# A change to a kernel

A Trainium2 kernel in Tile for eight cores. Each change is traced through the code before it is run; then its result is given, and at the end why.

## The inputs

From the reference program:

~~~python
D_MODEL = 1024
BATCH = 1
SEQ = 256
DEPTH = 2
N_EVEN = (DEPTH + 1) // 2
N_ODD = DEPTH // 2
A_QK_DIM = 64
A_V_DIM = 2 * A_QK_DIM
A_WIDTH = D_MODEL // 2
A_HEADS = A_WIDTH // A_V_DIM
ROPE_DIM = A_QK_DIM // 4
ROPE_THETA = 500000.0
Q_BLOCK = 128
B_WIDTH = D_MODEL // 2
B_HEADS = 8
B_HEAD_DIM = B_WIDTH // B_HEADS
CONV_WIDTH = 4
LRU_C = 8.0
IN_WIDTH = 3 * A_WIDTH + 2 * B_WIDTH
POOL_WINDOWS = (2, 4, 8, 16)
POOL_GROUPS = len(POOL_WINDOWS)
POOL_GROUP_DIM = D_MODEL // POOL_GROUPS
FFN_DIM = 2816
N_EXPERTS = 8
TOP_K = 2
EXPERT_DIM = 3584
NORM_EPS = 1e-6
SUBLN_EPS = 1e-5
kernel_name = "hybrid_diffattn_rglru_pool_moe"
~~~

The reference program's inputs, by name, type and shape, before any split over the cores:

~~~text
x: bfloat16 [1, 256, 1024]
ln_mix_even: bfloat16 [1, 1024]
w_in_even: bfloat16 [1, 1024, 2560]
lam_q1: bfloat16 [1, 64]
lam_k1: bfloat16 [1, 64]
lam_q2: bfloat16 [1, 64]
lam_k2: bfloat16 [1, 64]
subln_g: bfloat16 [1, 128]
conv_w: bfloat16 [1, 4, 512]
conv_b: bfloat16 [1, 512]
rg_wa: bfloat16 [1, 8, 64, 64]
rg_ba: bfloat16 [1, 8, 64]
rg_wx: bfloat16 [1, 8, 64, 64]
rg_bx: bfloat16 [1, 8, 64]
rg_lam: bfloat16 [1, 512]
w_out_even: bfloat16 [1, 1024, 1024]
ln_ffn_even: bfloat16 [1, 1024]
ffn_wg: bfloat16 [1, 1024, 2816]
ffn_wu: bfloat16 [1, 1024, 2816]
ffn_wd: bfloat16 [1, 2816, 1024]
ln_mix_odd: bfloat16 [1, 1024]
pool_w: bfloat16 [1, 4, 256, 256]
pool_scale: bfloat16 [1, 1024]
ln_ffn_odd: bfloat16 [1, 1024]
router_w: bfloat16 [1, 1024, 8]
moe_wg: bfloat16 [1, 8, 1024, 3584]
moe_wu: bfloat16 [1, 8, 1024, 3584]
moe_wd: bfloat16 [1, 8, 3584, 1024]
final_g: bfloat16 [1024]
~~~

## The kernel

This version passes the check below. Parts that the changes do not touch are left out, as marked.

~~~python
import ml_dtypes
import numpy as np
from concourse import bass, mybir
BF = mybir.dt.bfloat16
F16 = mybir.dt.float16
F32 = mybir.dt.float32
U32 = mybir.dt.uint32
ACTF = mybir.ActivationFunctionType
ALU = mybir.AluOpType
AXX = mybir.AxisListType.X
GROUPS = [list(range(8))]
ALLAX = ("core_a", "core_b", "hbm")
EPS = 1e-6
NS = 88
NO = 256 - NS
HO = NO // 2
DEPTH = 4
def input_shard_spec():
    return {
        "conv_w": (None, None, ALLAX),
        "conv_b": (None, ALLAX),
        "rg_wa": (None, ALLAX, None, None),
# ... lines 23 to 25 left out
        "rg_lam": (None, ALLAX),
        "w_out_even": (None, None, ALLAX),
        "ffn_wg": (None, None, ALLAX),
        "ffn_wu": (None, None, ALLAX),
# ... lines 30 to 58 left out
def kernel(tc, ins, outs):
# ... lines 60 to 69 left out
    SYNC = mybir.DependencyInfo(mybir.DependencyClass.Sync, mybir.DependencyReason.DATA)
    NOSYNC = mybir.DependencyInfo(mybir.DependencyClass.NoSync, mybir.DependencyReason.DATA)
    bulk = []
    def bulk_dma(o, i):
        d = nc.sync.dma_start(out=o, in_=i)
        if len(bulk) >= DEPTH:
            tc.add_manual_dep(d.ins, bulk[-DEPTH].ins.name, SYNC, reason="bulk depth")
        bulk.append(d)
        return d
    const = tc.sbuf_pool(name="const", bufs=1)
    moe = tc.sbuf_pool(name="moe", bufs=1)
    ps = tc.psum_pool(name="ps", bufs=8)
    with const as cp, moe as mp, ps as pp:
        def bank(shape, dt=F32, name="b"):
            return pp.tile(shape, dt, name=name, tag="ps")
        def warm(src, n):
            w = bank([128] + list(src.shape[1:]), F32, "warm")
            for _ in range(n):
                nc.tensor.matmul(w[:], onesm[:], src, start=True, stop=True)
        ta = cp.tile([128, 384], BF, name="ta")
        ident = ta[:, 0:128]
        ident16 = ta[:, 128:256].bitcast(F16)
        upper = ta[:, 256:384]
        iota = cp.tile([128, 256], BF, name="iota")
        vb = cp.tile([128, 32], F32, name="vb")
        onesm = cp.tile([128, 128], BF, name="onesm")
        ones1 = cp.tile([128, 128], BF, name="ones1")
        pw = cp.tile([128, 4, 2, 256], BF, name="pw")
        pw16 = pw[:].bitcast(F16)
        rwf = cp.tile([128, 8, 8], F32, name="rwf")
        cf = cp.tile([128, 4, 32], F16, name="cf")
        h3T = cp.tile([128, 8, 32], F32, name="h3T")
        gateh = cp.tile([32, 8, 1], F32, name="gateh")
        wcol = cp.tile([128, 2, 1], F32, name="wcol")
        hA = cp.tile([128, 2, 1024], F16, name="hA")
        wc = mp.tile([128, 7, 2, 8, 512], BF, name="mw")
        epst = cp.tile([128, 2], F32, name="epst")
        nc.vector.memset(epst[:, 0:1], EPS)
        nc.vector.memset(epst[:, 1:2], 1e-5)
        lnt = cp.tile([128, 8], F32, name="lnt")
        nc.scalar.preload_act_table_set("natural_log_exp_and_others")
        def rsqrt(o, i, tmp, e=0):
            n = i.shape[0]
            nc.scalar.activation(tmp, i, ACTF.Ln, bias=epst[0:n, e : e + 1])
            nc.scalar.activation(o, tmp, ACTF.Exp, scale=-0.5)
        G_LFE, G_LMO, G_LFO, G_FIN = 0, 8, 16, 24
        early = tc.sbuf_pool(name="early", bufs=1)
        with early as ep:
            x = ep.tile([128, 2, 1024], BF, name="x", tag="S4b")
            xv = ins["x"][0].rearrange("(a p) d -> p a d", p=128)
            rows0 = ep.tile([8, 128], BF, name="rows0")
            rowsA = ep.tile([7, 128], BF, name="rowsA")
            rowsC = ep.tile([3, 128], BF, name="rowsC")
            rowsB = ep.tile([32, 128], BF, name="rowsB")
            prow = ep.tile([1, 1024], BF, name="prow", tag="S5")
            nc.vector.memset(onesm[:], 1.0 / 1024.0)
            ji = ep.tile([128, 384], mybir.dt.int32, name="ji", tag="S4")
            nc.gpsimd.iota(ji[:], [[1, 384]], base=-128, channel_multiplier=-1)
            jm = ep.tile([128, 384], BF, name="jm")
            nc.vector.tensor_copy(jm[:], ji[:])
            nc.vector.tensor_scalar(ident, jm[:, 128:256], 0.0, None, ALU.is_equal)
            nc.vector.tensor_scalar(ident16, jm[:, 128:256], 0.0, None, ALU.is_equal)
            nc.vector.memset(rowsA[:], 0.0)
            kcs = ep.tile([128, 2, 256], F16, name="kcs", tag="U1")
            qcs = ep.tile([128, 2, 128], F16, name="qcs")
            nc.vector.memset(kcs[:, 0, :], 1.0)
            nc.vector.memset(kcs[:, 1, :], 0.0)
            nc.vector.memset(qcs[:, 0, :], 0.125)
            nc.vector.memset(qcs[:, 1, :], 0.0)
            nc.vector.memset(ones1[:], 1.0)
            win = ep.tile([128, 4, 8, 128], BF, name="win", tag="S8")
            wv_ = ins["w_in_even"][0].rearrange("(k p) f -> p k f", p=128)
            nc.sync.dma_start(out=x[:, 0, :], in_=xv[:, 0, :])
            nc.scalar.dma_start(out=x[:, 1, :], in_=xv[:, 1, :])
            nc.scalar.dma_start(out=rows0[:], in_=ins["ln_mix_even"][0].rearrange("(k p) -> k p", p=128))
            nc.sync.dma_start(out=win[:, 3, :, 0:64], in_=wv_[:, :, bass.ds(pid * 64 + 1536, 64)])
            nc.sync.dma_start(out=win[:, 3, :, 64:128], in_=wv_[:, :, bass.ds(pid * 64 + 2048, 64)])
            nc.sync.dma_start(out=win[:, 1], in_=wv_[:, :, bass.ds(h128 + 512, 128)])
            wax = ep.tile([64, 128], BF, name="wax")
            for p0 in (0, 64):
                nc.scalar.dma_start(out=kcs[p0 : p0 + 16].rearrange("p s t -> p (s t)"), in_=tk_d[:, :].bitcast(F16))
            nc.sync.dma_start(out=wax[:, 0:64], in_=ins["rg_wa"][0, 0])
            nc.sync.dma_start(out=wax[:, 64:128], in_=ins["rg_wx"][0, 0])
            nc.sync.dma_start(out=win[:, 0], in_=wv_[:, :, bass.ds(h128, 128)])
            nc.sync.dma_start(out=win[:, 2], in_=wv_[:, :, bass.ds(h128 + 1024, 128)])
            rot16 = ep.tile([128, 128], F16, name="rot16")
            nc.vector.memset(rot16[:], 0.0)
            woa = ep.tile([128, 4, 128], BF, name="woa")
            wor = ep.tile([128, 4, 128], BF, name="wor", tag="t1", bufs=2)
            nc.sync.dma_start(out=woa[:], in_=ins["w_out_even"][0, 0:512, :].rearrange("(h p) f -> p h f", p=128))
            nc.sync.dma_start(out=wor[:], in_=ins["w_out_even"][0, 512:1024, :].rearrange("(p j) f -> p j f", j=4))
            for p0 in (0, 64):
                nc.sync.dma_start(out=qcs[p0 : p0 + 16].rearrange("p s t -> p (s t)"), in_=tq_d[:, bass.ds(b128 * 2, 256)].bitcast(F16))
            for p0 in (0, 64):
                nc.sync.dma_start(out=rot16[p0 : p0 + 16, p0 : p0 + 16], in_=rot_d[0:16, 0:16].bitcast(F16))
            mk = ep.tile([128, 256], BF, name="mk")
            nc.vector.tensor_scalar(mk[:], jm[:, bass.ds(128 - b128, 256)], 0.0, -1e30, ALU.is_gt, ALU.mult)
            nc.vector.tensor_scalar(upper, jm[:, 128:256], 0.0, None, ALU.is_gt)
            jr = ep.tile([128, 256], mybir.dt.int32, name="jr", tag="R1")
            nc.gpsimd.dma_start(out=rowsA[0:4, 0:64], in_=ins["conv_w"][0])
            nc.gpsimd.dma_start(out=rowsA[4:5, 0:64], in_=ins["conv_b"][:, :])
            nc.gpsimd.dma_start(out=rowsA[5:6, 0:64], in_=ins["rg_lam"][:, :])
            nc.gpsimd.dma_start(out=rowsA[6:7, 0:64], in_=ins["rg_ba"][0])
            nc.gpsimd.dma_start(out=rowsA[6:7, 64:128], in_=ins["rg_bx"][0])
            nc.gpsimd.dma_start(out=rowsC[0:1, 0:64], in_=ins["lam_q1"][:, :])
            nc.gpsimd.dma_start(out=rowsC[0:1, 64:128], in_=ins["lam_q2"][:, :])
            nc.gpsimd.dma_start(out=rowsC[1:2, 0:64], in_=ins["lam_k1"][:, :])
            nc.gpsimd.dma_start(out=rowsC[1:2, 64:128], in_=ins["lam_k2"][:, :])
            nc.gpsimd.dma_start(out=rowsC[2:3, :], in_=ins["subln_g"][:, :])
            nc.gpsimd.dma_start(out=rowsB[0:8, :], in_=ins["ln_ffn_even"][0].rearrange("(k p) -> k p", p=128))
            nc.gpsimd.dma_start(out=rowsB[8:16, :], in_=ins["ln_mix_odd"][0].rearrange("(k p) -> k p", p=128))
            nc.gpsimd.dma_start(out=rowsB[16:24, :], in_=ins["ln_ffn_odd"][0].rearrange("(k p) -> k p", p=128))
            nc.gpsimd.dma_start(out=rowsB[24:32, :], in_=ins["final_g"][:].rearrange("(k p) -> k p", p=128))
            nc.gpsimd.dma_start(out=prow[:], in_=ins["pool_scale"][:, :])
            rwr = ep.tile([8, 1024], BF, name="rwr")
            nc.gpsimd.dma_start(out=rwr[:], in_=ins["router_w"][0].rearrange("(k p) e -> k (p e)", p=128))
            cfr = ep.tile([1, 128], F16, name="cfr")
            nc.gpsimd.dma_start(out=cfr[:], in_=cf_d[:, bass.ds(pid * 128, 128)].bitcast(F16))
            nc.gpsimd.iota(jr[:], [[1, 256]], base=0, channel_multiplier=0)
            nc.gpsimd.tensor_copy(iota[:], jr[:])
            wgu = ep.tile([128, 8, 704], BF, name="wgu", tag="S11")
            wgu16 = wgu[:].bitcast(F16)
            for hh in range(2):
                for s, nm in enumerate(("ffn_wg", "ffn_wu")):
                    bulk_dma(wgu[:, hh * 4 : hh * 4 + 4, s * 352 : (s + 1) * 352],
                             ins[nm][0, hh * 512 : hh * 512 + 512, :].rearrange("(k p) f -> p k f", p=128))
            bulk_dma(pw[:], ins["pool_w"][0].rearrange("g (i p) f -> p g i f", p=128))
            wdn = ep.tile([128, 3, 1024], BF, name="wdn")
            bulk_dma(wdn[:, 0:2, :], ins["ffn_wd"][0, 0:256, :].rearrange("(k p) f -> p k f", p=128))
            bulk_dma(wdn[0:96, 2, :], ins["ffn_wd"][0, 256:352, :])
            mg = ins["moe_wg"][0, 0].rearrange("(k p) f -> p k f", p=128)
            mu = ins["moe_wu"][0, 0].rearrange("(k p) f -> p k f", p=128)
            md = ins["moe_wd"][0, 0].rearrange("(j p) f -> p j f", p=128)
            for j in range(7):
                for s, src in ((0, mg), (1, mu)):
                    for k0, k1 in ((0, 4), (4, 6), (6, 8)) if j == 3 and s == 0 else ((0, 2), (2, 4), (4, 6), (6, 8)):
                        bulk_dma(wc[:, j, s, k0:k1, :], src[:, k0:k1, j * 512 : (j + 1) * 512])
            ssq = ep.tile([128, 2], F32, name="ssq")
            rcol = ep.tile([128, 2], F32, name="rcol")
            junk = ep.tile([128, 2, 1024], BF, name="junk", tag="S4")
            nc.scalar.activation(junk[:, 0, :], x[:, 0, :], ACTF.Square, scale=1.0 / 32.0, accum_out=ssq[:, 0:1])
            nc.vector.scalar_tensor_tensor(junk[:, 1, :], x[:, 1, :], 1.0 / 1024.0, x[:, 1, :], ALU.mult, ALU.mult, accum_out=ssq[:, 1:2])
            rsqrt(rcol[:], ssq[:], lnt[:, 0:2])
            warm(onesm[:], 36)
            pv0 = bank([128, 8], BF, "pv0")
            nc.tensor.transpose(pv0[:], rows0[:], ident[0:8, 0:8])
            v0 = ep.tile([128, 8], F32, name="v0")
            nc.vector.tensor_copy(v0[:], pv0[:])
            rd = ep.tile([128, 2, 128], F16, name="rd")
            for a in range(2):
                nc.vector.tensor_scalar(rd[:, a, :], ident16, rcol[:, a : a + 1], None, ALU.mult)
            xT = ep.tile([128, 8, 256], F16, name="xT", tag="xT")
            for kk in range(4):
                pt = bank([128, 2, 256], F32, f"pt{kk}")
                for j in range(2):
                    for a in range(2):
                        k = 2 * kk + j
                        nc.tensor.matmul(pt[:, j, a * 128 : (a + 1) * 128], x[:, a, k * 128 : (k + 1) * 128], rd[:, a, :], start=True, stop=True)
                nc.scalar.activation(xT[:, 2 * kk, :], pt[:, 0, :], ACTF.Copy, scale=v0[:, 2 * kk : 2 * kk + 1])
                nc.vector.tensor_scalar(xT[:, 2 * kk + 1, :], pt[:, 1, :], v0[:, 2 * kk + 1 : 2 * kk + 2], None, ALU.mult)
            PE_ = {mybir.EngineType.PE}
            xb = ep.tile([64, 259], F16, name="xb")
            nc.vector.memset(xb[:, 0:3], 0.0)
            gbs = ep.tile([128, 256], F32, name="gbs")
            gb = gbs[64:128, :]
            wj = ep.tile([64, 4, 128], F16, name="wj")
            cb16 = ep.tile([64, 1], F16, name="cb16")
            hb = ep.tile([128, 1], F32, name="hb")
            va = ep.tile([128, 7], F32, name="va")
            vc = ep.tile([128, 3], F32, name="vc")
            C_CB, C_LAM, C_BG = 4, 5, 6
            qs = ep.tile([128, 384], F16, name="qs", tag="U3")
            qc = ep.tile([128, 384], F16, name="qc", tag="U4")
            qkr = ep.tile([128, 384], F16, name="qkr")
            v = ep.tile([128, 2, 128], F16, name="v")
            lpr = ep.tile([128, 2], F32, name="lpr")
            onesf = ep.tile([128, 128], F32, name="onesf")
            nc.vector.memset(lpr[:], 0.0)
            nc.vector.memset(onesf[:], 1.0)
            lam4 = ep.tile([128, 4], F32, name="lam4")
            sg8 = ep.tile([128, 1], F32, name="sg8")
            mx = ep.tile([128, 12], F32, name="mx")
            pr = ep.tile([128, 2, 256], F16, name="pr")
            wt = ep.tile([128, 256], F16, name="wt")
            wT = ep.tile([128, 2, 128], F16, name="wT")
            on = ep.tile([128, 4], F32, name="on")
            oj = ep.tile([128, 128], F32, name="oj", tag="wTj")
            onb = ep.tile([128, 128], F16, name="onb")
            oT = ep.tile([128, 128], F16, name="oT")
            with tc.manual_schedule(engines=PE_):
                pva = bank([128, 7], BF, "pva")
                nc.tensor.transpose(pva[:], rowsA[:], ident[0:7, 0:7])
                nc.vector.tensor_copy(va[:], pva[:])
                for j in range(4):
                    nc.vector.tensor_scalar(wj[:, j, :], wax[:], va[0:64, j : j + 1], None, ALU.mult)
                nc.vector.tensor_copy(cb16[:], va[0:64, C_CB : C_CB + 1])
                pxg = bank([128, 256], F32, "pxg")
                for k in range(8):
                    nc.tensor.matmul(pxg[:], win[:, 3, k, :], xT[:, k, :], start=k == 0, stop=k == 7)
                nc.vector.tensor_copy(xb[:, 3:259], pxg[0:64, :])
                nc.scalar.copy(gb, pxg[64:128, :])
                pk = bank([128, 384], F32, "pk")
                for k in range(8):
                    nc.tensor.matmul(pk[:, 128:384], win[:, 1, k, :], xT[:, k, :], start=k == 0, stop=k == 7)
                nc.vector.tensor_tensor(qs[:, 128:384], pk[:, 128:384], kcs[:, 1, :], ALU.mult)
                nc.vector.tensor_tensor(qc[:, 128:384], pk[:, 128:384], kcs[:, 0, :], ALU.mult)
                pg = bank([128, 260], F32, "pg")
                for j in range(4):
                    nc.tensor.matmul(pg[:, 0:256], wj[:, j, :], xb[:, j : j + 256], start=j == 0, stop=j == 3)
                nc.tensor.matmul(pg[:, 256:257], wax[:], cb16[:], start=True, stop=True)
                nc.vector.scalar_tensor_tensor(hb[:], pg[:, 256:257], -1.0, va[:, C_BG : C_BG + 1], ALU.mult, ALU.subtract)
                pvc = bank([128, 3], BF, "pvc")
                nc.tensor.transpose(pvc[:], rowsC[:], ident[0:3, 0:3])
                nc.vector.tensor_copy(vc[:], pvc[:])
                nc.gpsimd.tensor_scalar(sg8[:], vc[:, 2:3], 0.8, None, ALU.mult)
                for m in range(2):
                    hs_ = slice(m * 64, m * 64 + 64)
                    nc.vector.tensor_tensor(lpr[hs_, m : m + 1], vc[hs_, 0:1], vc[hs_, 1:2], ALU.mult)
                pq = bank([128, 128], F32, "pq")
                for k in range(8):
                    nc.tensor.matmul(pq[:], win[:, 0, k, :], xT[:, k, bass.ds(b128, 128)], start=k == 0, stop=k == 7)
                nc.vector.tensor_tensor(qs[:, 0:128], pq[:], qcs[:, 1, :], ALU.mult)
                nc.vector.tensor_tensor(qc[:, 0:128], pq[:], qcs[:, 0, :], ALU.mult)
                sc = [bank([128, 256], F32, f"sc{m}") for m in range(2)]
                for m in range(2):
                    nc.tensor.matmul(sc[m][:], ident, mk, start=True, stop=False)
                plam = bank([128, 2], F32, "plam")
                nc.tensor.matmul(plam[:], onesf[:], lpr[:], start=True, stop=True)
                nc.scalar.activation(lam4[:, 0:2], plam[:], ACTF.Exp)
                nc.vector.tensor_tensor(lam4[:, 2:3], lam4[:, 1:2], lam4[:, 0:1], ALU.subtract)
                nc.vector.tensor_scalar(lam4[:, 3:4], lam4[:, 2:3], -0.2, None, ALU.add)
                prot = bank([128, 384], F32, "prot")
                nc.tensor.matmul(prot[:], rot16, qs[:], start=True, stop=False)
                nc.tensor.matmul(prot[:], ident16, qc[:], start=False, stop=True)
                nc.scalar.copy(qkr[:], prot[:])
                for m in range(2):
                    nc.tensor.matmul(sc[m][:], qkr[m * 64 : m * 64 + 64, 0:128], qkr[m * 64 : m * 64 + 64, 128:384], start=False, stop=True)
# ... lines 307 to 309 left out
                for a in range(2):
                    for k in range(8):
                        nc.tensor.matmul(pvv[:, a, :], xT[:, k, a * 128 : (a + 1) * 128], win[:, 2, k, :], start=k == 0, stop=k == 7)
                nc.scalar.copy(v[:], pvv[:])
                nc.vector.reciprocal(mx[:, 6:8], mx[:, 4:6])
                nc.vector.scalar_tensor_tensor(mx[:, 8:9], mx[:, 4:5], mx[:, 7:8], lam4[:, 3:4], ALU.mult, ALU.mult)
# ... lines 316 to 321 left out
                po = bank([128, 128], F32, "po")
                for a in range(2):
                    nc.tensor.matmul(po[:], wT[:, a, :], v[:, a, :], start=a == 0, stop=a == 1)
                nc.scalar.activation(oj[:], po[:], ACTF.Square, scale=mx[:, 9:10], accum_out=on[:, 0:1])
                rsqrt(on[:, 1:2], on[:, 0:1], lnt[:, 2:3], 1)
                nc.vector.tensor_scalar(onb[:], po[:], on[:, 1:2], mx[:, 6:7], ALU.mult, ALU.mult)
                pot = bank([128, 128], F16, "pot")
                nc.tensor.transpose(pot[:], onb[:], ident16)
                oTi = nc.vector.tensor_scalar(oT[:], pot[:], sg8[:], None, ALU.mult)
            sp = ep.tile([64, 8], F32, name="sp")
            lamp = va[0:64, C_LAM : C_LAM + 1]
            nc.vector.tensor_scalar(sp[:, 3:4], lamp, -1.0, None, ALU.mult)
            nc.vector.tensor_tensor(sp[:, 0:1], sp[:, 3:4], lamp, ALU.max)
            nc.scalar.activation(sp[:, 1:2], sp[:, 0:1], ACTF.Exp, scale=-1.0)
            nc.scalar.activation(sp[:, 2:3], sp[:, 1:2], ACTF.Ln, bias=1.0)
            nc.vector.tensor_scalar(sp[:, 4:5], sp[:, 3:4], 0.0, None, ALU.max)
            nc.vector.tensor_tensor(sp[:, 4:5], sp[:, 4:5], sp[:, 2:3], ALU.add)
            nc.vector.tensor_scalar(sp[:, 5:6], sp[:, 4:5], -8.0, None, ALU.mult)
            nc.vector.tensor_scalar(sp[:, 6:7], sp[:, 4:5], -16.0, None, ALU.mult)
            eg = ep.tile([128, 256], F32, name="eg", tag="U2")
            nc.scalar.activation(eg[:], pg[:, 0:256], ACTF.Exp, scale=-1.0, bias=hb[:])
            nc.scalar.activation(eg[:], eg[:], ACTF.Ln, bias=1.0)
            tr = ep.tile([64, 256], F32, name="tr", tag="U5")
            nc.scalar.activation(tr[:], eg[0:64, :], ACTF.Exp, scale=-1.0)
            a2 = ep.tile([64, 256], F32, name="a2", tag="U6")
            nc.scalar.activation(a2[:], tr[:], ACTF.Exp, scale=sp[:, 6:7])
            ti = ep.tile([64, 256], F32, name="ti", tag="U7")
            nc.scalar.activation(ti[:], eg[64:128, :], ACTF.Exp, scale=-1.0)
            nc.scalar.activation(a2[:], a2[:], ACTF.Ln, bias=1.0, scale=-(1.0 - 2.0**-24))
            nc.scalar.activation(a2[:], a2[:], ACTF.Exp, scale=0.5)
            av = ep.tile([64, 256], F32, name="av", tag="U8")
            nc.scalar.activation(av[:], tr[:], ACTF.Exp, scale=sp[:, 5:6])
            xc = ep.tile([64, 256], F32, name="xc")
            nc.vector.tensor_scalar(xc[:], xb[:, 3:259], va[0:64, 3:4], va[0:64, C_CB : C_CB + 1], ALU.mult, ALU.add)
            for j in (2, 1, 0):
                nc.vector.scalar_tensor_tensor(xc[:], xb[:, j : j + 256], va[0:64, j : j + 1], xc[:], ALU.mult, ALU.add)
            nc.vector.tensor_tensor(ti[:], ti[:], xc[:], ALU.mult)
            nc.vector.tensor_tensor(ti[:], ti[:], a2[:], ALU.mult)
            hs = ep.tile([64, 256], F32, name="hs", tag="U9")
            nc.vector.tensor_tensor_scan(hs[:], av[:], ti[:], 0.0, ALU.mult, ALU.add)
            g2 = ep.tile([128, 256], F32, name="g2", tag="U10")
            gu_ = g2[64:128, :]
            nc.vector.tensor_tensor(gu_, gb, gb, ALU.mult)
            nc.vector.tensor_scalar(gu_, gu_, 0.044715, 1.0, ALU.mult, ALU.add)
            nc.vector.tensor_tensor(gu_, gu_, gb, ALU.mult)
            nc.scalar.activation(gu_, gu_, ACTF.Exp, scale=-1.5957691216057308)
            nc.scalar.activation(gu_, gu_, ACTF.Ln, bias=1.0)
            nc.scalar.activation(gu_, gu_, ACTF.Exp, scale=-1.0)
            gg = ep.tile([64, 256], F32, name="gg", tag="R1")
            nc.vector.tensor_tensor(gg[:], gu_, gb, ALU.mult)
            rec = ep.tile([64, 256], BF, name="rec")
            nc.vector.tensor_tensor(rec[:], hs[:], gg[:], ALU.mult)
            recA = ep.tile([128, 4, 256], BF, name="recA")
            oA = ep.tile([128, 8, 128], F16, name="oA")
            h1A = ep.tile([128, 8, 272], BF, name="h1A")
            ssA = ep.tile([8, 256], F32, name="ssA")
            nc.gpsimd.memset(h1A[:, :, 0:16], 0.0)
            h1v = h1A[:, :, 16:272]
            with tc.collective(replica_groups=GROUPS, shared_outs=[recA[:], oA[:], h1v, ssA[:]], sems=4) as cc:
                i1 = cc.remote_dma_broadcast_einops(recA[:], rec[:], remote_sem=cc.sems[0], repeat="R (q j) f -> S (R q) j f", sizes={"j": 4})
                i2 = cc.remote_dma_broadcast_einops(oA[:], oT[:], remote_sem=cc.sems[1], repeat="R p f -> S p R f")
                cc.wait_inc(cc.sems[0], i1, acquire=[recA[:]])
                cc.wait_inc(cc.sems[1], i2, acquire=[oA[:]])
                pvb = bank([128, 32], BF, "pvb")
                nc.tensor.transpose(pvb[:], rowsB[:], ident[0:32, 0:32])
                vbi = nc.vector.tensor_copy(vb[:], pvb[:])
                tc.add_manual_dep(vbi.ins, oTi.ins.name, NOSYNC, reason="after attention")
                for k in range(8):
                    if k % 2 == 0:
                        nc.vector.tensor_scalar(wgu16[:, k, :], wgu[:, k, :], vb[:, G_LFE + k : G_LFE + k + 1], None, ALU.mult)
                    else:
                        nc.scalar.activation(wgu16[:, k, :], wgu[:, k, :], ACTF.Copy, scale=vb[:, G_LFE + k : G_LFE + k + 1])
                ppw = bank([128, 512], F32, "ppw0"), bank([128, 512], F32, "ppw1")
                for j in range(2):
                    nc.tensor.matmul(ppw[j][:], ones1[0:1, :], prow[0:1, j * 512 : (j + 1) * 512], start=True, stop=True)
                pm = bank([128, 256], F32, "pm")
                with tc.manual_schedule(engines=PE_):
                    for a in range(2):
                        nc.tensor.matmul(pm[:, a * 128 : (a + 1) * 128], x[:, a, bass.ds(pid * 128, 128)], ident, start=a == 0, stop=False)
                    prw = bank([128, 8, 8], BF, "prw")
                    for e in range(8):
                        nc.tensor.transpose(prw[:, e, :], rwr[:].rearrange("k (p e) -> k e p", e=8)[:, e, :], ident[0:8, 0:8])
                    pcf = bank([128, 128], F32, "pcf")
                    nc.tensor.matmul(pcf[:], ones1[0:1, :], cfr[:], start=True, stop=True)
                    nc.vector.tensor_copy(cf[:].rearrange("p a b -> p (a b)"), pcf[:])
                    nc.vector.tensor_tensor(rwf[:], prw[:].rearrange("p e k -> p k e"), vb[:, G_LFO : G_LFO + 8].unsqueeze(2).to_broadcast([128, 8, 8]), ALU.mult)
                    for j in range(4):
                        nc.tensor.matmul(pm[:], wor[:, j, :], recA[:, j, :], start=False, stop=False)
                    for h in range(4):
                        nc.tensor.matmul(pm[:], woa[:, h, :], oA[:, 2 * h : 2 * h + 2, :], start=False, stop=h == 3)
                h1o = ep.tile([128, 256], BF, name="h1o")
                nc.vector.tensor_copy(h1o[:], pm[:])
                sqo = ep.tile([128, 256], BF, name="sqo", tag="R9")
                nc.scalar.activation(sqo[:], pm[:], ACTF.Square)
                psq = bank([1, 256], F32, "psq")
                nc.tensor.matmul(psq[:], onesm[:, 0:1], sqo[:], start=True, stop=True)
                sso = ep.tile([1, 256], F32, name="sso")
                ssi = nc.vector.tensor_copy(sso[:], psq[:])
                i1 = cc.remote_dma_broadcast_einops(h1v, h1o[:], remote_sem=cc.sems[2], repeat="R p f -> S p R f")
                i2 = cc.remote_dma_broadcast_einops(ssA[:], sso[:], remote_sem=cc.sems[3], repeat="R p f -> S (R p) f")
                warm(h1o[:], 10)
                cc.wait_inc(cc.sems[2], i1, acquire=[h1v])
                cc.wait_inc(cc.sems[3], i2, acquire=[ssA[:]])
            for g in range(4):
                for i in range(2):
                    pwi = nc.vector.scalar_tensor_tensor(pw16[:, g, i, :], pw[:, g, i, :], vb[:, G_LMO + 2 * g + i : G_LMO + 2 * g + i + 1],
                                                   ppw[g // 2][:, (g % 2) * 256 : (g % 2) * 256 + 256], ALU.mult, ALU.mult)
                    tc.add_manual_dep(pwi.ins, ssi.ins.name, NOSYNC, reason="after exchange 2")
            rb2 = ep.tile([128, 256], F32, name="rb2", tag="R1")
            hid = ep.tile([128, 3, 256], BF, name="hid")
            pgus = []
            thb = ep.tile([128, 3, 256], F32, name="thb", tag="xT")
            with tc.manual_schedule(engines=PE_):
                for f in range(3):
                    m = 128 if f < 2 else 96
                    pgu = bank([128, 2, 256], F32, f"pgu{f}")
                    pgus.append(pgu)
                    for s in range(2):
                        for k in range(8):
                            c0 = s * 352 + f * 128
                            nc.tensor.matmul(pgu[0:m, s, :], wgu16[:, k, c0 : c0 + m], h1A[:, k, 16:272], start=k == 0, stop=k == 7)
                    if f == 0:
                        prb = bank([128, 256], F32, "prb")
                        nc.tensor.matmul(prb[:], onesf[0:8, :], ssA[:], start=True, stop=True)
            nc.scalar.activation(rb2[:], prb[:], ACTF.Ln, bias=epst[:, 0:1])
            rbe = nc.scalar.activation(rb2[:], rb2[:], ACTF.Exp, scale=-0.5)
            tsil = nc.scalar.preload_act_table_set("silu_and_others")
            tc.add_manual_dep(tsil.ins, rbe.ins.name, NOSYNC, reason="table after norm")
            for f in range(3):
                m = 128 if f < 2 else 96
                t1 = ep.tile([128, 2, 256], F32, name=f"t1_{f}", tag="t1", bufs=2)
                for s in range(2):
                    nc.vector.tensor_tensor(t1[0:m, s], pgus[f][0:m, s], rb2[0:m, :], ALU.mult)
                th = thb[:, f, :]
                sil = nc.scalar.activation(th[0:m], t1[0:m, 0, :], ACTF.Silu)
                tc.add_manual_dep(sil.ins, tsil.ins.name, NOSYNC, reason="table first")
                nc.vector.tensor_tensor(hid[0:m, f, :], th[0:m], t1[0:m, 1, :], ALU.mult)
            tln = nc.scalar.preload_act_table_set("natural_log_exp_and_others")
            tc.add_manual_dep(tln.ins, sil.ins.name, NOSYNC, reason="table after silu")
            es = ep.tile([128, 8, 8, 48], BF, name="es", tag="S11")
            nc.gpsimd.memset(es[:, 0, :, 0:16], 0.0)
            pds = [bank([128, 2, 256], F32, f"pd{i}") for i in range(4)]
            def fdown(i, fs):
                for j in range(2):
                    dt_ = 2 * i + j
                    for f in fs:
                        m = 96 if f == 2 else 128
                        nc.tensor.matmul(pds[i][:, j, :], wdn[0:m, f, dt_ * 128 : (dt_ + 1) * 128], hid[0:m, f, :],
                                         start=f == 0 and j == 0, stop=f == 2 and j == 1)
            def fevac(i):
                pdv = pds[i][:].rearrange("p j (s t) -> p s j t", s=8)
                sl = slice(2 * i, 2 * i + 2)
                ev = (nc.vector.tensor_copy, nc.scalar.copy)
                ev[i % 2](es[:, :, sl, 16:48], pdv)
                ev[i % 2](es[:, 1:8, sl, 0:16], pdv[:, 0:7, :, 16:32])
# ... lines 477 to 481 left out
            e3 = ep.tile([128, 8, 384], BF, name="e3", tag="S8")
# ... lines 483 to 487 left out
            sq2 = ep.tile([128, 8, 48], BF, name="sq2", tag="U4")
            h2s = ep.tile([128, 8, 48], F32, name="h2s", tag="U1")
            for hh in range(2):
                ks = slice(hh * 4, hh * 4 + 4)
                ph2 = bank([128, 4, 48], F32, f"ph2_{hh}")
                nc.tensor.matmul(ph2[:], ident, h1A[:, ks, bass.ds(pid * 32, 48)], start=True, stop=False)
                for r in range(8):
                    nc.tensor.matmul(ph2[:], ident, e3[:, r, hh * 192 : hh * 192 + 192], start=False, stop=r == 7)
                nc.scalar.activation(sq2[:, ks], ph2[:], ACTF.Square)
                nc.vector.tensor_copy(h2s[:, ks], ph2[:])
# ... lines 498 to 501 left out
            r2 = ep.tile([128, 48], F32, name="r2")
            rsqrt(r2[:], pr2[:], r2[:])
            xn = ep.tile([128, 8, 48], F16, name="xn", tag="U3")
            nc.vector.tensor_tensor(xn[:], h2s[:], r2[:].unsqueeze(1).to_broadcast([128, 8, 48]), ALU.mult)
            ws = ep.tile([128, 8, 32], F16, name="ws", tag="U2")
            s2 = ep.tile([128, 6, 48], F16, name="s2", tag="U5")
            s4 = ep.tile([128, 4, 48], F16, name="s4", tag="U6")
            s8 = ep.tile([128, 2, 48], F16, name="s8", tag="U7")
# ... lines 510 to 518 left out
            dd = ep.tile([128, 8, 32], F16, name="dd", tag="U8")
# ... lines 520 to 526 left out
            sq3 = ep.tile([128, 8, 32], BF, name="sq3", tag="U9")
            nc.scalar.activation(sq3[:], h3T[:], ACTF.Square)
            h3g = ep.tile([128, 8, 32], BF, name="h3g", tag="U10")
# ... lines 530 to 533 left out
            with tc.manual_schedule(engines=PE_):
# ... lines 535 to 538 left out
                for k in range(8):
                    nc.tensor.transpose(pt3[k // 4][:, k % 4, :], h3g[:, k, :], ident)
            t8 = ep.tile([32, 8], F32, name="t8")
            i8 = ep.tile([32, 8], U32, name="i8")
            i8f = ep.tile([32, 8], F32, name="i8f")
            gt = ep.tile([32, 4], F32, name="gt")
            oh = ep.tile([32, 2, 8], F32, name="oh")
            lg = ep.tile([32, 8], F32, name="lg")
            r3 = ep.tile([32, 1], F32, name="r3")
# ... lines 548 to 560 left out
            h3n = ep.tile([32, 1024], F16, name="h3n", tag="S4")
# ... lines 562 to 564 left out
            with tc.collective(replica_groups=GROUPS, shared_outs=[hA[:], wcol[:]], sems=2) as cc:
# ... lines 566 to 569 left out
                cc.wait_inc(cc.sems[1], i2, acquire=[wcol[:]])
        late = tc.sbuf_pool(name="late", bufs=1, reuse_waits="tile")
        with late as lp:
            md_t = lp.tile([128, 4, 28, 256], BF, name="md")
# ... lines 574 to 577 left out
            mask = lp.tile([128, 2], BF, name="mask")
# ... lines 579 to 584 left out
            slot = lp.tile([128, 2], F32, name="slot")
            nc.vector.scalar_tensor_tensor(slot[:], ppos[:, 0:2], 1.0, mask[:], ALU.add, ALU.mult)
            more = lp.tile([1, 1], mybir.dt.int32, name="more")
            nc.vector.tensor_scalar(more[:], ppos[0:1, 2:3], float(NS), None, ALU.is_gt)
            ecO = pw[:].rearrange("p g i f -> p (g i) f")
            nc.gpsimd.memset(ecO, 0.0)
            ecs = [lp.tile([128, 8, n, 32], BF, name=f"ec{n}") for n in (6, 2)]
            sel = lp.tile([128, 2, NS], BF, name="sel")
            selg = lp.tile([128, 2, NS], F16, name="selg")
            for a in range(2):
                nc.vector.tensor_scalar(sel[:, a, :], iota[:, 1 : 1 + NS], slot[:, a : a + 1], None, ALU.is_equal)
            xg = lp.tile([128, 8, NS], F16, name="xg")
            for i in range(2):
                px = bank([128, 4, NS], F32, f"px{i}")
                for k in range(4):
                    for a in range(2):
                        kk = i * 4 + k
                        nc.tensor.matmul(px[:, k, :], hA[:, a, kk * 128 : (kk + 1) * 128], sel[:, a, :], start=a == 0, stop=a == 1)
                if i == 0:
                    nc.vector.tensor_copy(xg[:, 0:4, :], px[:])
                else:
                    nc.scalar.copy(xg[:, 4:8, :], px[:])
            sh = lp.tile([128, 2, 8, 32], BF, name="sh")
            h3h = lp.tile([128, 2, 8, 32], BF, name="h3h")
            hid2 = lp.tile([128, 28, NS], BF, name="hid2")
            lsilu = None
            for i in range(14):
# ... lines 612 to 618 left out
                th2 = lp.tile([128, 192], F32, name=f"th2_{i}", tag="th2", bufs=3)
# ... lines 620 to 622 left out
                if i == 2:
# ... lines 624 to 628 left out
                    G = lp.tile([NS, 256], F16, name="G")
                    nc.vector.tensor_copy(G[:].rearrange("n (p a) -> n a p", a=2), pG[:])
            selo = lp.tile([128, 2, NO], F16, name="selo")
            slo = lp.tile([128, 2], F32, name="slo")
            xo = ecs[0][:].rearrange("p s n t -> p (s n t)")[:, 0 : 8 * NO].bitcast(F16).rearrange("p (k n) -> p k n", k=8)
            Go = sh[0:HO].bitcast(F16).rearrange("p h k t -> p h (k t)")
            ARMS = (mybir.EngineType.PE, mybir.EngineType.DVE, mybir.EngineType.Activation)
            crowd = nc.values_load(more[:], min_val=0, max_val=1)
            with tc.If(crowd != 0, preferred_fallthrough_block=False):
                if True:
                    if True:
# ... lines 640 to 666 left out
                        with tc.For_i(0, 28) as f:
# ... lines 668 to 676 left out
                            tho = lp.tile([128, 192], F32, name="tho", tag="th2", bufs=3)
# ... lines 678 to 696 left out
            tc.add_manual_dep(ptab.ins, lsilu.ins.name, NOSYNC, reason="table after silu")
            fA = [lp.tile([128, 2, 768], BF, name="fA0"), lp.tile([128, 2, 129], F32, name="fA1")]
            fo = [lp.tile([32, 768], BF, name="fo0"), lp.tile([32, 129], F32, name="fo1")]
            e5s = [lp.tile([128, 8, n * 32], BF, name=f"e5_{n}") for n in (6, 2)]
# ... lines 701 to 705 left out
            def down(q, f0, f1):
                if f0 == 0:
                    pyq[q] = [bank([128, NS], F32, f"py2_{q}{j}") for j in range(2)]
                for f in range(f0, f1):
                    for j in range(2):
                        nc.tensor.matmul(pyq[q][j][:], md_t[:, q, f, j * 128 : (j + 1) * 128], hid2[:, f, :], start=f == 0, stop=f == 27)
            def evac(q):
                yT = lp.tile([128, 2, NS], F16, name=f"yT{q}", tag="yT", bufs=2)
                nc.vector.tensor_copy(yT[:, 0, :], pyq[q][0][:])
                nc.scalar.copy(yT[:, 1, :], pyq[q][1][:])
                return yT
            def flip(q, yT):
                y = lp.tile([NS, 2, 128], F16, name=f"y{q}", tag="y", bufs=2)
                for j in range(2):
                    pyt = bank([NS, 128], F16, f"pyt{q}{j}")
                    nc.tensor.transpose(pyt[:], yT[:, j, :], ident16)
                    (nc.vector.tensor_copy, nc.scalar.copy)[j](y[:, j, :], pyt[:])
                return y
            def down_direct(q, f0, f1, st):
                if f0 == 0:
                    st += [bank([NS, 128], F32, f"py2_{q}{j}") for j in range(2)]
                for f in range(f0, f1):
                    for j in range(2):
                        nc.tensor.matmul(st[j][:], hid2[:, f, :], md_t[:, q, f, j * 128 : (j + 1) * 128], start=f == 0, stop=f == 25)
            hT = wc[0:NS, 2, 0].rearrange("p k f -> p (k f)")[:, 0:256].rearrange("p (i f) -> p i f", i=2)
            hG = wc[:, 3, 0].rearrange("p k f -> p (k f)")[:, 0:512].rearrange("p (i t) -> p i t", i=2)
            def scatter_a():
                pht = bank([NS, 2, 128], BF, "pht")
                for i in range(2):
                    nc.tensor.transpose(pht[:, i, :], hid2[:, 26 + i, :], ident)
                nc.vector.tensor_copy(hT, pht[:])
            def scatter_b():
                phg = bank([128, 2, 256], F32, "phg")
                for i in range(2):
                    nc.tensor.matmul(phg[:, i, :], hT[:, i, :], G[:], start=True, stop=True)
                nc.vector.tensor_copy(hG, phg[:])
            pc3 = []
            def open3():
                pc3.extend(bank([128, 256], F32, f"pc3{j}") for j in range(2))
                for i in range(2):
                    nc.tensor.matmul(pc3[i][:], ident, ecO[:, 6 + i, :], start=True, stop=False)
            def place(q, y):
                pc = pc3 if q == 3 else [bank([128, 256], F32, f"pc{q}{j}") for j in range(2)]
                o = ecs[q // 3]
                for j in range(2):
                    oj_ = o[:, :, (q % 3) * 2 + j, :]
                    pcj = pc[j][:].rearrange("p (s t) -> p s t", s=8)
                    if q == 3 and j == 0:
                        for i in range(2):
                            for f in (26, 27):
                                nc.tensor.matmul(pc[i][:], md_t[:, q, f, i * 128 : (i + 1) * 128], hG[:, f - 26, :], start=False, stop=False)
                    nc.tensor.matmul(pc[j][:], y[:, j, :], G[:], start=q < 3, stop=True)
                    if q == 3:
                        (nc.vector.tensor_copy, nc.scalar.copy)[j](oj_, pcj)
                    else:
                        nc.vector.tensor_tensor(oj_, pcj, ecO[:, 2 * q + j, :].rearrange("p (s t) -> p s t", s=8), ALU.add)
            def sums(h, cc, inc):
                d0, n = (0, 6) if h == 0 else (6, 2)
                ds_ = slice(d0, d0 + n)
                ph4 = bank([128, n, 32], F32, f"ph4_{h}")
                for j in range(2):
                    nc.tensor.matmul(ph4[:], ident, h3h[:, j, ds_], start=j == 0, stop=False)
                cc.wait_inc(cc.sems[h], inc, acquire=[e5s[h][:]])
                for r in range(8):
                    nc.tensor.matmul(ph4[:], ident, e5s[h][:, r, :], start=False, stop=r == 7)
                nc.vector.tensor_tensor(h4g[:, ds_], ph4[:], vb[:, G_FIN + d0 : G_FIN + d0 + n].unsqueeze(2).to_broadcast([128, n, 32]), ALU.mult)
                nc.scalar.activation(sq4[:, ds_], ph4[:], ACTF.Square)
            def norm(h, pr4, pt4):
                for k in range(*((0, 6) if h == 0 else (6, 8))):
                    nc.tensor.transpose(pt4[2 if k > 5 else k // 4][:, k % 2 if k > 5 else k % 4, :], h4g[:, k, :], ident)
                for k in range(*((0, 6) if h == 0 else (6, 8))):
                    nc.tensor.matmul(pr4[:], sq4[:, k, :], onesm[:, 0:1], start=k == 0, stop=k == 7)
            with tc.collective(replica_groups=GROUPS, shared_outs=[e[:] for e in e5s + fA], sems=4) as cc:
                incs = []
                def send(h):
                    incs.append(cc.remote_dma_broadcast_einops(e5s[h][:], ecs[h][:].rearrange("p s k t -> p s (k t)"), remote_sem=cc.sems[h],
                                                               rearrange="R p S f -> S p R f"))
                with tc.manual_schedule(engines={mybir.EngineType.PE}):
# ... lines 784 to 805 left out
                    y3 = lp.tile([NS, 2, 128], F16, name="y3", tag="y", bufs=2)
                    nc.vector.tensor_copy(y3[:, 0, :], st[0][:])
                    nc.scalar.copy(y3[:, 1, :], st[1][:])
                    place(3, y3)
                    send(1)
# ... lines 811 to 814 left out
                    nc.vector.tensor_copy(fo[0][:, 0:512], pt4[0][:].rearrange("p k f -> p (k f)"))
                    nc.scalar.copy(fo[0][:, 512:768], pt4[1][:].rearrange("p k f -> p (k f)"))
                    def gather(h):
                        return cc.remote_dma_broadcast_einops(fA[h][:], fo[h][:], remote_sem=cc.sems[2 + h],
                                                              repeat="R (q a) d -> S (R q) a d", sizes={"a": 2})
# ... lines 820 to 824 left out
                tc.add_manual_dep(ln4.ins, ptab.ins.name, NOSYNC, reason="table first")
# ... lines 826 to 832 left out
            for a in range(2):
                nc.vector.tensor_scalar(ob[:, a, 0:768], fA[0][:, a, :], r4[a], None, ALU.mult)
                nc.sync.dma_start(out=ov[:, a, 0:768], in_=ob[:, a, 0:768])
            for a in range(2):
                nc.scalar.activation(ob[:, a, 768:1024], fA[1][:, a, 0:128].bitcast(BF), ACTF.Copy, scale=r4[a])
            nc.scalar.dma_start(out=ov[:, :, 768:1024], in_=ob[:, :, 768:1024])
~~~

## The check

Each version is built for the chip and then run in the instruction-level simulator with its race detector on. The run must end, and the outputs must be finite and agree with the reference within bounds. A version can fail by a data race, a semaphore race, a deadlock, NaN or inf, wrong values, a read of memory that it has not written, or a refusal by the build. The simulator fills memory that was never written with NaN and refuses most reads of bytes that still belong to an earlier tile. Tile gives a tile its slot at its first write; tiles of one tag take their slots in the order in which the code first writes them, while other ready work may be reordered; a deadlock over slots is found when the kernel is built.

## Change 1, to the kernel above

~~~diff
--- before.py
+++ after.py
@@ -156,7 +156,8 @@
             nc.vector.memset(rot16[:], 0.0)
             woa = ep.tile([128, 4, 128], BF, name="woa")
             wor = ep.tile([128, 4, 128], BF, name="wor", tag="t1", bufs=2)
-            nc.sync.dma_start(out=woa[:], in_=ins["w_out_even"][0, 0:512, :].rearrange("(h p) f -> p h f", p=128))
+            wob = ep.tile([128, 4, 128], BF, name="wob", tag="t1", bufs=2)
+            nc.sync.dma_start(out=wob[:], in_=ins["w_out_even"][0, 0:512, :].rearrange("(p j) f -> p j f", j=4))
             nc.sync.dma_start(out=wor[:], in_=ins["w_out_even"][0, 512:1024, :].rearrange("(p j) f -> p j f", j=4))
             for p0 in (0, 64):
                 nc.sync.dma_start(out=qcs[p0 : p0 + 16].rearrange("p s t -> p (s t)"), in_=tq_d[:, bass.ds(b128 * 2, 256)].bitcast(F16))
@@ -227,6 +228,9 @@
                         nc.tensor.matmul(pt[:, j, a * 128 : (a + 1) * 128], x[:, a, k * 128 : (k + 1) * 128], rd[:, a, :], start=True, stop=True)
                 nc.scalar.activation(xT[:, 2 * kk, :], pt[:, 0, :], ACTF.Copy, scale=v0[:, 2 * kk : 2 * kk + 1])
                 nc.vector.tensor_scalar(xT[:, 2 * kk + 1, :], pt[:, 1, :], v0[:, 2 * kk + 1 : 2 * kk + 2], None, ALU.mult)
+            sel = ep.tile([128, 128, 7], BF, name="sel", tag="S4")
+            nc.gpsimd.memset(sel[:], 0.0)
+            nc.gpsimd.tensor_copy(sel[:, :, 3], ident)
             PE_ = {mybir.EngineType.PE}
             xb = ep.tile([64, 259], F16, name="xb")
             nc.vector.memset(xb[:, 0:3], 0.0)
@@ -394,6 +398,12 @@
                 ppw = bank([128, 512], F32, "ppw0"), bank([128, 512], F32, "ppw1")
                 for j in range(2):
                     nc.tensor.matmul(ppw[j][:], ones1[0:1, :], prow[0:1, j * 512 : (j + 1) * 512], start=True, stop=True)
+                pwo = bank([128, 4, 128], F32, "pwo")
+                for h in range(4):
+                    for j in range(4):
+                        nc.tensor.matmul(pwo[:, h, :], sel[:, 32 * h : 32 * h + 32, 3 - j : 7 - j], wob[:, j, :], start=h == 0 and j == 0, stop=h == 3 and j == 3)
+                nc.vector.tensor_copy(woa[:, 0:2], pwo[:, 0:2])
+                nc.scalar.copy(woa[:, 2:4], pwo[:, 2:4])
                 pm = bank([128, 256], F32, "pm")
                 with tc.manual_schedule(engines=PE_):
                     for a in range(2):
~~~

### Trace

1. Hunks in the diff's order.
- Hunk 1: adds `wob` [128,4,128] BF in tag `t1` (bufs=2). The sync DMA of rows 0:512 of `w_out_even` now fills `wob` as `(p j) f`, and no longer fills `woa`.
- Hunk 2: adds `sel` [128,128,7] BF in tag `S4`, a GpSimd memset and a GpSimd copy of `ident` into index 3.
- Hunk 3: adds PSUM tile `pwo` [128,4,128] F32 in tag `ps`, 16 matmuls from `sel` and `wob`, and two copies into `woa[:, 0:2]` and `woa[:, 2:4]`.

2. Does `wob` receive the expected rows? `rearrange("(p j) f -> p j f", j=4)` on 512 rows gives p=128 and `wob[p,j,:]` = W[4p+j]. The shape equals the tile's, and each partition gets all four j. Every byte read later is written by this DMA.

3. Can tag `t1` deadlock or clash? Slots go by first write: `wob`, `wor`, then `t1_0`, `t1_1`, `t1_2`. The first two take both slots. `t1_0` waits for the last `pwo` matmul, and `t1_1` for the last `wor` matmul in `pm`. Neither reader depends on a `t1` tile: `pgus` come after `h1A`, which comes after `pm`. `t1_2` takes a slot after `th` and `hid` have consumed `t1_0`. The cycle does not exist. `wob` is 1024 bytes against 2048 for `t1_f`, so the slot does not grow.

4. Tag `S4`, one slot: printed users are `ji` (1536 bytes), `junk` (4096), then `sel` (128*7*2 = 1792), then `h3n` (2048). `junk` is written by the two sum-of-squares instructions, which stand before `sel` in the code and have no later printed reader, so the memset waits only on them. `h3n` comes far later, after `sel`'s matmuls. No growth.

5. Is `sel` right before its read? `memset(sel[:], 0.0)` writes all 896 elements per partition. `tensor_copy(sel[:, :, 3], ident)` then writes 128 elements at step 7. `ident` was made by the `is_equal` on DVE. Both GpSimd operands are SBUF. The two writes stay on the same partitions, and Tile orders the overlap. The later `sel = lp.tile(...)` only rebinds the name after these matmuls were traced.

6. Selection by hand. `sel[p,m,c]` is 1 only for m=p, c=3. Slice `3 - j : 7 - j` is 3:7 at j=0, 2:6 at j=1 and 0:4 at j=3, within 0..6. In it, local c hits index 3 when c=j. So column 4m'+c of the weights is 1 for p=32h+m' and c=j.
- h=0, j=0: output row 4m' = W[4m'].
- h=1, j=2: output row 4m'+2 = W[4(32+m')+2] = W[128+4m'+2].
- h=3, j=3: output row 127 (m'=31) = W[4*127+3] = W[511].
Hence `pwo[r,h,:]` = W[128h+r], exactly the old `(h p) f` content. Products by 1 and 0 in fp32 keep bf16 values exact.

7. Is the stationary operand legal? It has 128 partitions and free dims [7,32],[1,4], 128 columns in all. The Trainium skill's SBUF page takes partitions from dim 0 and allows later element steps, with starts at element multiples; an odd bf16 offset such as 3 satisfies that. The skill says nothing against a two-dimensional column pattern; this remains a small builder risk.

8. PSUM flags. `pwo` is 4*128*4 = 2048 bytes, one bank. `start` only at h=0, j=0 clears the whole bank's bits; per the PSUM page, h=1, j=0 then finds its columns clear and overwrites, and j=1..3 accumulate. Could h=1 be scheduled ahead of h=0? All 16 depend on the same `sel` copy and `wob` DMA and the same slot, and they write one bank of one tile, so Tile keeps them in code order; PE completes matmuls in order.

9. Do the two copies collide on the bank? DVE reads columns 0:256 and ACT 256:512 of one bank. Tile serializes same-bank accesses of two engines within a tensor, as with `pt`. Outputs are SBUF BF and disjoint, covering all of `woa`.

10. Slots of `ps`: near here come `pvb`, `ppw0`, `ppw1`, `pwo`, `pm`, `prw`, `pcf`, `psq`: eight. Long-lived are `ppw0/1`, freed after `ssi`. `pwo` is freed by two copies that need only its matmuls. Earlier `pg` is freed by `eg`, which needs no later bank. Later `pgu0..2` plus `prb` plus `ppw` make six. No cycle.

11. The moved read: `woa[:, h, :]` in `pm` inside the manual PE order now follows the copies. Those wait on `pwo`, which stands ahead of that block and reads nothing made in it, so PE cannot wait on itself.

12. No fault found. The riskiest new access is the shifted `sel` slice as weights; `sel[:, 32 * h : 32 * h + 32, 3 - j : 7 - j]` with the single `start` closes it to the old `woa`. Residual doubt is builder acceptance of that operand. Forecast: it passes.

Verdict before the run: it passes the check (chance of passing: 85 in 100).

### Result

The version was refused by the build.

~~~text
AssertionError: matmul: the stationary operand (lhsT) lowers to [[896, 128], [7, 32], [1, 4]], which must be a [K, M] pattern with exactly one free dimension (got 3 dims including the partition dim); slice or rearrange lhsT so its free dims merge (the compiler back end: "RHS AP can only have one free dimension")
~~~

## Trying a fix

The build refuses `sel[:, 32 * h : 32 * h + 32, 3 - j : 7 - j]` as stationary operand of the `pwo` matmuls. In the message 896 = 128 * 7 is the partition step of `sel`, `[7, 32]` is the row slice and `[1, 4]` the inner slice. They cannot merge: after 4 elements the next run starts 7 on, not 4. The change's matmul line, with the 7-wide tile, sets this off; step 7 met the doubt but left it open.

A repair must give the same selection with one free dimension. Column r needs a one where 4p + j = 128h + r. With row length 4 and ones at flat index 4p + 3, the contiguous run from 128h + 3 - j has exactly that. The largest end is 515, so 516 elements suffice. Changing the matrix keeps the contiguous `wob` load.

~~~diff
--- before.py
+++ after.py
@@ -229,7 +229,7 @@
                 nc.scalar.activation(xT[:, 2 * kk, :], pt[:, 0, :], ACTF.Copy, scale=v0[:, 2 * kk : 2 * kk + 1])
                 nc.vector.tensor_scalar(xT[:, 2 * kk + 1, :], pt[:, 1, :], v0[:, 2 * kk + 1 : 2 * kk + 2], None, ALU.mult)
-            sel = ep.tile([128, 128, 7], BF, name="sel", tag="S4")
+            sel = ep.tile([128, 516], BF, name="sel", tag="S4")
             nc.gpsimd.memset(sel[:], 0.0)
-            nc.gpsimd.tensor_copy(sel[:, :, 3], ident)
+            nc.gpsimd.tensor_copy(sel[:].rearrange("p (m c) -> p m c", c=4)[:, 0:128, 3], ident)
             PE_ = {mybir.EngineType.PE}
             xb = ep.tile([64, 259], F16, name="xb")
@@ -402,5 +402,5 @@
                 for h in range(4):
                     for j in range(4):
-                        nc.tensor.matmul(pwo[:, h, :], sel[:, 32 * h : 32 * h + 32, 3 - j : 7 - j], wob[:, j, :], start=h == 0 and j == 0, stop=h == 3 and j == 3)
+                        nc.tensor.matmul(pwo[:, h, :], sel[:, 128 * h + 3 - j : 128 * h + 131 - j], wob[:, j, :], start=h == 0 and j == 0, stop=h == 3 and j == 3)
                 nc.vector.tensor_copy(woa[:, 0:2], pwo[:, 0:2])
                 nc.scalar.copy(woa[:, 2:4], pwo[:, 2:4])
~~~

Each stationary slice is now 128 adjacent elements, `[1, 128]`, so the refusal goes. For h=3, j=3 it starts at 384, and p=127 has its one at 511, column 127, giving W[511]. For h=0, j=3 the start is 0 and p=0 lands in column 3. The tile shrinks to 1032 bytes in `S4`, and the memset writes all of it. What remains is a slot or bank ordering fault that the build had not reached. Chance of passing: 88 in 100.

The patched version passed the check.

The run confirms that the build takes the 128-element slices of the 516-wide `sel` and that the outputs agree with the reference; the feared slot or bank fault did not show. The patched version was not run on a chip. The patch cures the fault for the check, adds no ordering, and gives up nothing of the change: `wob`, the placement matmuls and both copies into `woa` stay. The three edited lines were run only together.

## Why change 1 failed

The build's message gives the rule: a matmul's stationary operand must be a [K, M] pattern with exactly one free dimension. Two free dims of more than one element each merge only if the outer step equals the inner step times the inner count. Before the change there was no `sel` in tag `S4`; `woa` was filled by DMA, and its matmuls take `woa[:, h, :]`, one contiguous run.

On a chip. The build refuses this version, so no program exists and nothing reaches a chip.

The trace in hindsight. Step 7 went wrong. It wrote the right pattern, "free dims [7,32],[1,4], 128 columns in all", then set it aside with "The skill says nothing against a two-dimensional column pattern", which took not having found a rule as leave. It leaned on later element steps and start alignment, which do not settle how many free dims a stationary operand may have. The missing test was whether the two dims merge. The stationary operands in the printed passing matmuls, such as `win[:, 3, k, :]` or `rot16`, have one free dim, while a moving operand such as `h1A[:, ks, bass.ds(pid * 32, 48)]` has two; that contrast hinted at the limit but does not state it.

Step 12 called the slice closed and left builder acceptance as residual doubt, though that point decided the case. Step 6's selection arithmetic holds: the patched version selects the same rows.

To carry over. When a change builds a matmul's stationary operand from a slice or a rearranged view that keeps more than one free dim, write out its [step, count] list and check that the free dims merge into one: outer step equal to inner step times inner count.
